# A change to a kernel

A Trainium2 kernel in raw Bass for eight cores. Each change is traced through the code before it is run; then its result is given, and at the end why.

## The inputs

From the reference program:

~~~python
D_MODEL = 2048
BATCH = 4
SEQ = 2048
DEPTH = 1
GRID_W = 64
CTX_LEN = 256
HEAD_DIM = 128
N_Q_HEADS = 12
N_KV_HEADS = 4
Q_PER_KV = N_Q_HEADS // N_KV_HEADS
N_FOURIER_GROUPS = 4
FOURIER_GROUP_DIM = 128
ATTN_WIDTH = N_Q_HEADS * HEAD_DIM
KV_WIDTH = N_KV_HEADS * HEAD_DIM
FOURIER_WIDTH = N_FOURIER_GROUPS * FOURIER_GROUP_DIM
IN_WIDTH = ATTN_WIDTH + 2 * KV_WIDTH + FOURIER_WIDTH
MIX_WIDTH = ATTN_WIDTH + FOURIER_WIDTH
D_FF = 4 * D_MODEL
Q_BLOCK = 128
ROPE_THETA = 10000.0
ROPE_AXIS_DIM = HEAD_DIM // 2
N_MOD = 6
EPS = 1e-6
kernel_name = "hybrid_gqa_fourier_dit_prefix_layer"
def setup_inputs(seed: int = 0) -> dict:
    key = jax.random.key(seed)
    ks = jax.random.split(key, 16)
    f32 = jnp.float32
    n = lambda k, shape, s: jax.random.normal(k, shape, f32) * s
    return {
        "x": n(ks[0], (BATCH, SEQ, D_MODEL), 1.0),
        "c": n(ks[1], (BATCH, D_MODEL), 1.0),
        "ctx": n(ks[2], (BATCH, CTX_LEN, D_MODEL), 1.0),
        "c_ctx": n(ks[3], (D_MODEL,), 1.0),
        "w_ada": n(ks[4], (DEPTH, D_MODEL, N_MOD * D_MODEL), D_MODEL ** -0.5),
        "b_ada": n(ks[5], (DEPTH, N_MOD * D_MODEL), 0.02),
        "norm1_g": 1.0 + n(ks[6], (DEPTH, D_MODEL), 0.02),
        "w_in": n(ks[7], (DEPTH, D_MODEL, IN_WIDTH), D_MODEL ** -0.5),
        "q_norm_g": 1.0 + n(ks[8], (DEPTH, HEAD_DIM), 0.02),
        "k_norm_g": 1.0 + n(ks[9], (DEPTH, HEAD_DIM), 0.02),
        "w_fourier": n(ks[10], (DEPTH, N_FOURIER_GROUPS, FOURIER_GROUP_DIM, FOURIER_GROUP_DIM), FOURIER_GROUP_DIM ** -0.5),
        "w_out": n(ks[11], (DEPTH, MIX_WIDTH, D_MODEL), MIX_WIDTH ** -0.5),
        "norm2_g": 1.0 + n(ks[12], (DEPTH, D_MODEL), 0.02),
        "w_mlp1": n(ks[13], (DEPTH, D_MODEL, D_FF), D_MODEL ** -0.5),
        "w_mlp2": n(ks[14], (DEPTH, D_FF, D_MODEL), D_FF ** -0.5),
        "final_norm_g": 1.0 + n(ks[15], (D_MODEL,), 0.02),
    }
~~~

## The kernel

This version passes the check below. Parts that the changes do not touch are left out, as marked.

~~~python
import numpy as np
from contextlib import ExitStack
import concourse.bass as bass
import concourse.mybir as mybir
from concourse.bass_utils import run_bass_kernel_spmd
F32 = mybir.dt.float32
BF16 = mybir.dt.bfloat16
ALU = mybir.AluOpType
AF = mybir.ActivationFunctionType
AX = mybir.AxisListType
D = 2048
SEQ = 2048
BATCH = 4
CTX = 256
NOWN = 1024
HD = 128
NQH = 12
NKV = 4
DFF = 8192
EPS = 1e-6
NKEY = 2304
KB = 1024
ARENA_BYTES = 207 * KB + 768
SCALE = float(HD) ** -0.5
GH = NQH // NKV
NT = 18
NB = 16
NPAIR = 9
NUNIT = 32
NSTEP = NUNIT * NPAIR
NQK = 42
QKU = [(t, 3) for t in range(NT)] + [(t, cb) for cb in range(3) for t in range(8)]
ADAORD = (2, 3, 5)
NADA = 73
def rope_no(u):
    return u if u < 16 else u - 2
def pool_adds(u):
    return u + 1 if u < 16 else 16 if u < 18 else u - 1
def ada_ticks():
    out = []
    for m in ADAORD:
        out += [('mm', m, kc) for kc in range(16)] + [('row', m, 0)]
        if m == 3:
            out += [('sel', m, 0)]
        else:
            for jb in range(4):
                out += [('bc', m, jb), ('add', m, jb)]
            out += [('nil', m, 0)]
    return out
def four_ticks():
    out = [('w', n, g, 0) for n in range(2) for g in range(4)]
    for hq in range(2):
        for g in range(4):
            out += [('f', hq, g, c) for c in range(4)] + [('x', hq, g, 0)] + [('s', hq, g, c) for c in range(4)]
            out += [('o', hq, g, 0), ('o', hq, g, 1)]
    return out
# ... lines 57 to 105 left out
def build_program():
    nc = bass.Bass("TRN2", target_bir_lowering=False)
    def din(name, shape, dt=F32):
        return nc.dram_tensor(name, list(shape), dt, kind="ExternalInput").ap()
# ... lines 110 to 118 left out
    w_in = din("w_in", [D, 3072])
# ... lines 120 to 134 left out
    out_d = nc.dram_tensor("out", [NOWN, D], F32, kind="ExternalOutput").ap()
    with ExitStack() as st:
        arena = st.enter_context(nc.sbuf_tensor("arena", [128, ARENA_BYTES // 4], F32))
        psum = st.enter_context(nc.psum_tensor("psum", [128, 4096], F32))
        def AV(off, nbytes, dt=F32):
            off, nbytes = int(off), int(nbytes)
            assert off % 4 == 0 and nbytes % 4 == 0 and off + nbytes <= ARENA_BYTES, (off, nbytes)
            a = arena[:, off // 4:(off + nbytes) // 4]
            if dt == BF16:
                a = a.bitcast(BF16)
            return a
        def PS(bank):
            return psum[:, bank * 512:(bank + 1) * 512]
        def PSB(bank):
            return psum[:, bank * 512:(bank + 1) * 512].bitcast(BF16)
# ... lines 150 to 155 left out
        STP = AV(o, 1024, BF16).rearrange("p (k m) -> p k m", k=16); o += 1024
# ... lines 157 to 165 left out
        WB = [AV(base, 16 * KB, BF16).rearrange("p (k n) -> p k n", k=16), AV(base + 16 * KB, 16 * KB, BF16).rearrange("p (k n) -> p k n", k=16)]
# ... lines 167 to 169 left out
        VW = 130
# ... lines 171 to 176 left out
        PQ = AV(P0, 8 * KB, BF16).rearrange("p (v c n) -> p v c n", v=2, c=4)
        hT = AV(H0, 72 * KB, BF16).rearrange("p (t k n) -> p t k n", t=NT, k=16)
        XT = [AV(QT0 + i * 8 * KB, 8 * KB) for i in range(4)]
        XN = [AV(o_, 4 * KB, BF16) for o_ in (QT0 + 32 * KB, QT0 + 36 * KB, P0, P0 + 4 * KB)]
        JUNK1 = AV(T0 + 16 * KB, 4 * KB, BF16)
        MODROW1 = AV(QT0 + 40 * KB, 2 * KB)
        VT = [AV(QT0 + ((i + 4) % 8) * 4 * KB, 4 * KB, BF16).rearrange("p (k n) -> p k n", k=16) for i in range(8)]
        UF = [AV(QT0 + 32 * KB + i * 2 * KB, 2 * KB) for i in range(3)]
        ADA1 = [AV(o_, 8 * KB, BF16).rearrange("p (a n) -> p a n", a=2) for o_ in (T0, T0 + 8 * KB, P0 + 8 * KB)]
        ADAK = [AV(QT0 + i * 8 * KB, 8 * KB, BF16).rearrange("p (a n) -> p a n", a=2) for i in (2, 0, 1)]
        ADA2 = [AV(base + i * 8 * KB, 8 * KB, BF16).rearrange("p (a n) -> p a n", a=2) for i in (2, 3, 0, 1)]
        SHB = AV(P0 + 8 * KB, 4 * KB, BF16).rearrange("p (k n) -> p k n", k=16)
        RV = AV(T0, 2 * KB)
        KHI = AV(QT0 + 32 * KB, KB, BF16)
        KROW = AV(P0 + 13 * KB, KB, BF16)
        ONE2 = AV(T0 + 20 * KB, 512, BF16).rearrange("p (a n) -> p a n", a=2)
        sgn = AV(T0 + 20 * KB + 512, 4)
        EXT = AV(P0 + 12 * KB, KB, BF16)[0:3, :]
        UFX = AV(QT0 + 38 * KB, 2 * KB)[0:1, :]
        MODROWK = AV(P0 + 14 * KB, 2 * KB)
        VROW = MODROWK
        SQ = AV(T0, 2 * KB)
        RA = [AV(T0 + 2 * KB + i * 2 * KB, 2 * KB) for i in range(2)]
        RB = [AV(T0 + 6 * KB + i * 2 * KB, 2 * KB) for i in range(2)]
        XB = [AV(T0 + 10 * KB + i * KB, KB, BF16) for i in range(3)]
        ROPE = [AV(T0 + 13 * KB + i * KB, KB).rearrange("p (a n) -> p a n", a=2) for i in range(7)]
        mixT = AV(H0, 32 * KB, BF16).rearrange("p (k n) -> p k n", k=16)
        FT = AV(H0 + 32 * KB, 16 * KB, BF16).rearrange("p (c a n) -> p c a n", c=4, a=2)
        PT = [AV(H0 + 48 * KB + i * 1536, 1536, BF16).rearrange("p (c n) -> p c n", c=2) for i in range(4)]
        ON = [AV(H0 + 54 * KB + i * 768, 768, BF16) for i in range(2)]
        ABT = [AV(H0 + 56 * KB + i * 2 * KB, 2 * KB, BF16).rearrange("p (a n) -> p a n", a=2) for i in range(2)]
# ... lines 208 to 212 left out
        SELR = AV(H0 + 67 * KB, 2 * KB).rearrange("p (j n) -> p j n", j=4)
        ALT = AV(H0 + 69 * KB, 2 * KB, BF16)[0:3, :]
        ACC = [AV(P0, 8 * KB), AV(P0 + 8 * KB, 8 * KB)] + [AV(QT0 + t * 8 * KB, 8 * KB) for t in range(6)]
        E0 = QT0 + 48 * KB
        assert E0 + 12 * KB <= P0
        WOF = AV(H0 + 32 * KB, 16 * KB, BF16).rearrange("p (k n) -> p k n", k=16)
        GT1 = AV(T0 + 4 * KB, 8 * KB)
        GT2 = AV(T0 + 12 * KB, 8 * KB)
        TMPE = [AV(E0 + i * 2 * KB, 2 * KB) for i in range(4)]
# ... lines 222 to 228 left out
        RSC = [AV(H0 + 56 * KB + i * 2 * KB, 2 * KB) for i in range(4)]
        FGB = AV(base, 8 * KB)
        JH = AV(base + 8 * KB, 4 * KB, BF16)
        def st3(n):
            return (n % 32) * 3
        def st12(u):
            return 96 + (u % 13) * 12
        def col(c):
            return stat[:, c:c + 1]
        x3 = lambda ap: ap.rearrange("p (h d) -> p h d", h=4)
        x5 = lambda ap: ap.rearrange("p (h a f d) -> p h a f d", h=4, a=2, f=2)
        def sem(name):
            return st.enter_context(nc.semaphore(name))
# ... lines 242 to 244 left out
        l_adk = [sem('l_adk%d' % i) for i in range(3)]
# ... lines 246 to 255 left out
        p_ada1, d_mrow, p_sel, d_modc, d_gs = sem('p_ada1'), sem('d_mrow'), sem('p_sel'), sem('d_modc'), sem('d_gs')
        p_v, a_vev = sem('p_v'), sem('a_vev')
        d_fold, p_u, a_uf, d_pq = sem('d_fold'), sem('p_u'), sem('a_uf'), sem('d_pq')
        d_shb, p_shk, d_krow = sem('d_shb'), sem('p_shk'), sem('d_krow')
        d_sh, a_sh = sem('d_sh'), sem('a_sh')
        p_qk, a_qst, d_qred, a_ra, d_qrb, d_qcos, d_qctx = (sem('p_qk'), sem('a_qst'), sem('d_qred'), sem('a_ra'), sem('d_qrb'), sem('d_qcos'), sem('d_qctx'))
        g_rope, g_xb, p_qfl, a_qev = sem('g_rope'), sem('g_xb'), sem('p_qfl'), sem('a_qev')
        p_adk, p_vp, d_vrow = sem('p_adk'), sem('p_vp'), sem('d_vrow')
# ... lines 264 to 270 left out
        SHIFT_TICKS = (16, 17)
        U_TICKS = (1, 3, 5, 7)
        NOPEN = 6
        WU_XN = (6, 9, 12, 14)
        FP = ((0, 2), (1, 3), (4, 6), (5, 7))
        UF_DONE = (2, 3, 5, 6)
        ACT_KC = (1, 3, 5, 7, 9, 11, 13, 15)
        DVE_KC = (0, 2, 4, 6, 8, 10, 12, 14)
        LATE_FLIPS = {6: (0,), 7: (1,), 8: (2,), 9: (3, 4, 5), 10: (6,), 11: (7, 8)}
        PIECE_AT = {1: 3, 2: 4, 4: 5, 7: 6, 10: 7}
        K4_TICKS = [0] * 6 + [2 if t in (6, 16) else 1 for t in range(6, NT)]
        def ada1_need(m, p):
            return 16 * ((0 if m == 1 else (3, 3, 2)[p % 3]) + p // 3 + 1)
        def bank_u(n):
            return (18 + n) % 4
        def bank_qk(u):
            return (2 + u) % 4 if u < 4 else u if u < NOPEN else u % 4
        def bank_s(k):
            return 2 - 2 * (k % 2)
        def bank_flip(v):
            return 6 if v == 0 else 4 + (v + 1) % 3
        def a_item(b, j, tg):
            return 8 * b + (4 * tg + j if b == 0 else 2 * j + tg)
        def b7_full(m, a):
            return {2: 3 + a, 3: 7, 5: 8 + a}[m]
        def norm_ahead(t):
            return ((3,), (), (4,), (5,), (6, 7), (8, 9))[t] if t < 6 else (t + 4,) if t + 4 < NT else ()
        def flip_ahead(t):
            return ((2,), (), (3,), (4,), (5,), (6, 7))[t] if t < 6 else (t + 2,) if t + 2 < NT else ()
        def flips_behind(u):
            return LATE_FLIPS[u] if u < 12 else (u - 3,)
        def xt_done(t):
            return 16 * (t // 4 + 1)
        def pe_modulation(e, m, kc, bank, slots, p):
            for jb in range(4):
                ins = e.matmul(PS(bank)[32 * jb:32 * jb + 32, :], lhsT=STP[:, kc, :], rhs=slots[p % len(slots)][:, kc % 2, jb * 512:(jb + 1) * 512],
                               start=kc == 0, stop=kc == 15, skip_group_check=True)
            return ins
        def pe_select(e, bank, row):
            for q in range(4):
                ins = e.matmul(PS(bank)[:, q * 8:(q + 1) * 8], lhsT=row[:, q * 128:(q + 1) * 128], rhs=sel8, start=True, stop=True)
            return ins
        def pe_flip_x(e, t, b0):
            e.wait_ge(d_xn, t + 1)
            for half in range(2):
                if t == 2:
                    e.wait_ge(d_xev, half + 1)
                if t > 2:
                    e.wait_ge(d_xev, 2 * (t - 1) + half + 1)
                for k8 in range(8):
                    kc = half * 8 + k8
                    ins = e.transpose(out=PSB(b0 + half)[:, k8 * 128:(k8 + 1) * 128], in_=XN[t % 4][:, kc * 128:(kc + 1) * 128], identity=ident)
                ins.then_inc(p_xfl, 1)
        def pe_ada1(e, m, kc):
            if kc % 2 == 0:
                e.wait_ge(l_ada[(kc // 2) % 3], ada1_need(m, kc // 2))
            if kc == 0 and m == 0:
                e.wait_ge(d_modc, 1)
            ins = pe_modulation(e, m, kc, 7, ADA1, kc // 2)
            if kc % 2 or kc == 15:
                ins.then_inc(p_ada1, 1)
        def pe_tokens(e):
# ... lines 333 to 338 left out
            for kc in (14, 15):
                pe_ada1(e, 1, kc)
            e.wait_ge(d_mrow, 1)
            e.wait_ge(l_cst, 80)
            pe_select(e, 7, MODROW1).then_inc(p_sel, 1)
            kc = 0
            for t in range(NT):
# ... lines 346 to 372 left out
        def pe_fourier_input(e):
            kc = 4
            for c, pair in enumerate(FP):
                for a, i in enumerate(pair):
                    n = 2 * c + a
                    pe_project_u(e, i, n)
                    if n in U_TICKS:
                        pe_ada1(e, 0, kc)
                        pe_ada1(e, 0, kc + 1)
                        kc += 2
        def pe_qk_flip(e, u, bank):
            if u in (16, 17):
                e.wait_ge(d_qctx, u - 15)
            else:
                e.wait_ge(g_xb, pool_adds(u))
            for h in range(4):
                ins = e.transpose(out=PSB(bank)[:, h * 128:(h + 1) * 128], in_=XB[u % 3][:, h * 128:(h + 1) * 128], identity=ident)
            return ins
        def pe_adk(e, tick):
            if tick < 16:
                if tick % 2 == 0:
                    e.wait_ge(l_adk[(tick // 2) % 3], 16 * (tick // 6 + 1))
                if tick == 0:
                    e.wait_ge(d_modc, 2)
                ins = pe_modulation(e, 4, tick, 7, ADAK, tick // 2)
                if tick % 2:
                    ins.then_inc(p_adk, 1)
            elif tick == 17:
                e.wait_ge(d_mrow, 3)
                pe_select(e, 7, MODROWK).then_inc(p_sel, 1)
        def pe_qk_unit(e, u, t, slot, ending):
            for k in range(16):
                ins = e.matmul(PS(bank_qk(u)), lhsT=hT[:, t, k, :], rhs=WB[slot][:, k, :], start=k == 0, stop=ending and k == 15)
            if ending:
                ins.then_inc(p_qk, 1)
        def pe_k_row(e, u, t):
            e.matmul(PS(bank_qk(u)), lhsT=ONE2[:, 1 if t >= 16 else 0, :], rhs=KROW, start=False, stop=True).then_inc(p_qk, 1)
        def pe_shift_rows(e):
            for k in range(16):
                e.matmul(PS(6)[0:64, :], lhsT=SHB[:, k, 0:64], rhs=WB[1][:, k, :], start=k == 0, stop=k == 15, skip_group_check=True)
                ins = e.matmul(PS(6)[64:128, :], lhsT=SHB[:, k, 64:128], rhs=WB[0][:, k, :], start=k == 0, stop=k == 15, skip_group_check=True)
            ins.then_inc(p_shk, 1)
        def pe_value_row(e):
            e.wait_ge(d_shb, 5)
            e.wait_ge(l_wb[0], 64)
            e.wait_ge(d_modc, 3)
            for k in range(16):
                ins = e.matmul(PS(7), lhsT=SHB[:, k, :], rhs=WB[0][:, k, :], start=k == 0, stop=k == 15)
            ins.then_inc(p_vp, 1)
        def pe_k_first(e):
            e.wait_ge(l_wb[0], 32)
            for u in range(NOPEN):
                if u == 0:
                    e.wait_ge(a_uf, 5)
                elif u == 1:
                    e.wait_ge(d_pq, 7)
                elif u == 2:
                    e.wait_ge(a_uf, 6)
                elif u == 3:
                    e.wait_ge(d_pq, 9)
                pe_qk_unit(e, u, u, 0, False)
                if u == 2:
                    pe_ada1(e, 0, 12)
                    pe_ada1(e, 0, 13)
                if u == 4:
                    pe_ada1(e, 0, 14)
                    pe_ada1(e, 0, 15)
            e.wait_ge(d_mrow, 2)
            pe_select(e, 7, MODROW1).then_inc(p_sel, 1)
            e.wait_ge(d_shb, 4)
            pe_shift_rows(e)
            pe_adk(e, 0)
            pe_adk(e, 1)
            e.wait_ge(d_krow, 2)
            for u in range(NOPEN):
                pe_k_row(e, u, u)
        def pe_qk(e):
            pe_k_first(e)
            tick = 2
            for u, (t, cb) in enumerate(QKU):
                if u < NOPEN:
                    continue
                slot = (0, 1, 0, 1)[0 if cb == 3 else cb + 1]
                if cb < 3 and t == 0:
                    e.wait_ge(l_wb[slot], (80, 48, 96)[cb])
                if u == NT:
                    e.wait_ge(d_sh, 8)
                    e.wait_ge(a_sh, 8)
                e.wait_ge(a_ra, u - 5 if u < 10 else u - 3)
                pe_qk_unit(e, u, t, slot, cb < 3)
                if cb == 3:
                    pe_k_row(e, u, t)
                for v in flips_behind(u):
                    if v == 0:
                        e.wait_ge(d_krow, 4)
                    if v == 1:
                        e.wait_ge(a_qev, 1)
                    if v == 2 or v == 3:
                        e.wait_ge(a_ra, v + 3)
                    if v >= 4:
                        e.wait_ge(a_qev, v - 2)
                    pe_qk_flip(e, v, bank_flip(v)).then_inc(p_qfl, 1)
                for _ in range(K4_TICKS[t] if cb == 3 else 1 if cb == 0 and t >= 1 else 0):
                    pe_adk(e, tick)
                    tick += 1
        def pe_scores(e, k):
            ui, pr = divmod(k, NPAIR)
            qt, kh = divmod(ui, NKV)
            b0 = bank_s(k)
            if k == 0:
                e.wait_ge(a_ra, NQK - 2)
                e.wait_ge(a_qev, NT + 1)
            if k == 1:
                e.wait_ge(a_ra, NQK)
                e.wait_ge(a_qev, NQK - 3)
            if k >= 2:
                e.wait_ge(a_pt, k - 1)
            if pr == 0 and qt >= 5:
                e.wait_ge(d_b6, qt - 4)
            for i in range(2):
                ch = pr * 2 + i
                ins = e.matmul(PS(b0 + i)[:, 0:GH * 128].rearrange("p (g n) -> p g n", g=GH), lhsT=kT[:, kh, ch * 128:(ch + 1) * 128],
                               rhs=qT[:, kh * GH:(kh + 1) * GH, qt * 128:(qt + 1) * 128], start=True, stop=True)
            ins.then_inc(p_s, 1)
# ... lines 497 to 510 left out
        def pe_ada2(e, what, m, a, t7):
# ... lines 512 to 520 left out
            elif what == 'sel':
                e.wait_ge(d_b7, t7)
                pe_select(e, 7, MODROW2).then_inc(p_b7, 1)
            elif what == 'bc':
                e.wait_ge(d_b7, t7)
                e.wait_ge(l_selr, 16)
                e.matmul(PS(7), lhsT=SELR[:, a, :], rhs=MODROW2, start=True, stop=True).then_inc(p_b7, 1)
        def pe_fourier(e, what, x, g, c, t6):
            if what == 'w':
# ... lines 530 to 553 left out
        def pe_attention_flip(e, ui, t6):
            e.wait_ge(d_b6, t6)
            e.wait_ge(d_on, 2 * ui + 2)
            for g in range(GH):
                ins = e.transpose(out=PSB(6)[:, g * 128:(g + 1) * 128], in_=ON[ui % 2][:, g * 128:(g + 1) * 128], identity=ident)
            ins.then_inc(p_b6, 1)
# ... lines 560 to 679 left out
        def act_root(e, src, c, k, chain, junk):
            e.activation(out=junk, in_=src, func=AF.Square, accum_out=col(c)).then_inc(chain, 1)
            e.wait_ge(chain, 3 * k + 1)
            e.activation(out=col(c + 1), in_=col(c), func=AF.Ln, scale=1.0 / D, bias=EPS).then_inc(chain, 1)
            e.wait_ge(chain, 3 * k + 2)
            e.activation(out=col(c + 2), in_=col(c + 1), func=AF.Exp, scale=-0.5).then_inc(chain, 1)
        def act_norm_x(e, t):
            e.wait_ge(l_xt[t % 4], xt_done(t))
            act_root(e, XT[t % 4], st3(t), t, a_xst, JUNK1)
        def act_v(e, t):
            e.wait_ge(p_v, t + 1)
            e.copy(out=V1[:, t, :, 0:128], in_=PS(t % 4).rearrange("p (h d) -> p h d", h=NKV)).then_inc(a_vev, 1)
        def act_tokens(e):
# ... lines 693 to 703 left out
            act_v(e, NT - 1)
        def act_shift(e, kc):
            v = hT[:, 0:8, kc, :]
            e.activation(out=v, in_=v, func=AF.Identity, bias=modcol[:, 0, kc, 0:1], scale=1.0).then_inc(a_sh, 1)
        def act_fourier_input(e):
            for c in range(4):
                n = 2 * c
                if c == 0:
                    e.wait_ge(p_xfl, 36)
                    e.wait_ge(l_cst, 80)
                e.wait_ge(p_u, n + 1)
                if c >= 2:
                    e.wait_ge(d_pq, (3, 5)[c - 2])
                e.copy(out=UF[c % 2], in_=PS(bank_u(n))).then_inc(a_uf, 1)
                if c % 2 == 0:
                    e.mul(out=UF[2], in_=PS(bank_u(n)), mul=fcol[:, c * 4 + 2:c * 4 + 3]).then_inc(a_uf, 1)
        def act_qk_scale(e, u):
            c, ra = st12(u), RA[u % 2]
            e.wait_ge(a_qst, 3 * u + 3)
            if u >= 2:
                e.wait_ge(g_xb, pool_adds(u - 2))
            if u in (18, 19):
                e.wait_ge(d_qctx, u - 17)
            for h in range(4):
                ins = e.activation(out=ra[:, h * 128:(h + 1) * 128], in_=PS(bank_qk(u))[:, h * 128:(h + 1) * 128], func=AF.Copy, scale=col(c + 8 + h))
            ins.then_inc(a_ra, 1)
        def act_qk(e):
            for u, (t, cb) in enumerate(QKU):
                c = st12(u)
                e.wait_ge(p_qk, u + 1)
                if u == 0:
                    e.wait_ge(d_modc, 2)
                if u >= 1:
                    e.wait_ge(d_qred, u)
# ... lines 738 to 740 left out
                if u >= 3:
                    v = u - 3
                    tv, cv = QKU[v]
                    e.wait_ge(p_qfl, v + 1)
                    if v == 0:
                        e.wait_ge(d_krow, 4)
                        e.wait_ge(p_u, 8)
                    if v == NT:
                        e.wait_ge(p_adk, 8)
                    dst = kT[:, :, tv * 128:(tv + 1) * 128] if cv == 3 else qT[:, cv * 4:(cv + 1) * 4, tv * 128:(tv + 1) * 128]
                    e.copy(out=dst, in_=PSB(bank_flip(v))[:, 0:512].rearrange("p (h n) -> p h n", h=4)).then_inc(a_qev, 1)
                e.wait_ge(d_qred, u + 1)
                e.activation(out=stat[:, c + 4:c + 8], in_=stat[:, c:c + 4], func=AF.Ln, scale=1.0 / HD, bias=EPS).then_inc(a_qst, 1)
                e.wait_ge(a_qst, 3 * u + 2)
                e.activation(out=stat[:, c + 8:c + 12], in_=stat[:, c + 4:c + 8], func=AF.Exp, scale=-0.5).then_inc(a_qst, 1)
                if 5 <= u < 13:
                    e.wait_ge(p_qk, 8)
                    act_shift(e, ACT_KC[u - 5])
            act_qk_scale(e, NQK - 1)
        def act_attention(e):
            for k in range(NSTEP):
                b0 = bank_s(k)
                e.wait_ge(p_s, k + 1)
                if k >= 4:
                    e.wait_ge(p_pv, k - 3)
                src = psum[:, b0 * 512:(b0 + 2) * 512].rearrange("p (c n) -> p c n", c=2)[:, :, 0:GH * 128]
                e.activation(out=PT[k % 4], in_=src, func=AF.Exp, scale=SCALE).then_inc(a_pt, 1)
        def act_n2flip(e, g, kps):
            for kp in kps:
                kc = kp * 2 + 1
                e.wait_ge(p_n2, 8 * g + kp + 1)
                e.wait_ge(d_n2e, 8 * g + kp + 1)
                e.activation(out=h2T[:, kc, g * 512:(g + 1) * 512], in_=PSB(4 + kp % 4)[:, 512:1024], func=AF.Identity,
                             scale=gs[:, 2, kc:kc + 1], bias=modcol[:, 3, kc, 0:1]).then_inc(a_n2e, 1)
# ... lines 775 to 809 left out
        def act_square(e, t, lo, hi, quarter, c, done):
            e.wait_ge(d_bacc, 2 * (16 * (NB - 2) + 2 * t) + quarter + (2 if lo == 0 else 1))
            if done:
                e.wait_ge(a_fs, done)
            e.activation(out=JH[:, lo:hi], in_=ACC[t][:, lo:hi], func=AF.Square, accum_out=col(c)).then_inc(a_fs, 1)
# ... lines 815 to 855 left out
        def dve_norm_x(e, t):
            c = st3(t)
            e.wait_ge(a_xst, 3 * t + 3)
            if t >= 4:
                e.wait_ge(p_xfl, 2 * (t - 4) + 2)
            e.tensor_scalar(out=XN[t % 4], in0=XT[t % 4], scalar1=col(c + 2), scalar2=None, op0=ALU.mult).then_inc(d_xn, 1)
        def dve_flip_x(e, t, b0):
            k = 1 if t >= 16 else 0
            for half in range(2):
                e.wait_ge(p_xfl, 2 * t + half + 1)
                e.tensor_tensor(out=hT[:, t, half * 8:(half + 1) * 8, :], in0=PSB(b0 + half).rearrange("p (k n) -> p k n", k=8),
                                in1=gs[:, k, half * 8:(half + 1) * 8].unsqueeze(2).to_broadcast([128, 8, 128]), op=ALU.mult).then_inc(d_xev, 1)
        def dve_columns(e, m, bank, done):
            e.tensor_tensor(out=modcol[:, m].rearrange("p (j q) r -> p q j r", q=4), in0=PS(bank)[:, 0:32].rearrange("p (q j r) -> p q j r", q=4, j=4),
                            in1=bcol[:, m].rearrange("p (j q) -> p q j", q=4).unsqueeze(3).to_broadcast([128, 4, 4, 2]), op=ALU.add).then_inc(done, 1)
        def dve_gs(e, k, m, r, gcol):
            e.scalar_tensor_tensor(out=gs[:, k, :], in0=modcol[:, m, :, r], scalar=1.0, in1=gcol, op0=ALU.add, op1=ALU.mult).then_inc(d_gs, 1)
# ... lines 873 to 902 left out
        def dve_fold(e, i):
            t = (i // 4) * 8 + i % 4
            e.scalar_tensor_tensor(out=VT[i], in0=hT[:, t + 4], scalar=fcol[:, 16:17],
                                   in1=hT[:, t], op0=ALU.mult, op1=ALU.add).then_inc(d_fold, 1)
        def dve_shift(e, kc):
            v = hT[:, 0:8, kc, :]
            e.tensor_scalar(out=v, in0=v, scalar1=modcol[:, 0, kc, 0:1], scalar2=None, op0=ALU.add).then_inc(d_sh, 1)
        def dve_fourier_input(e):
            e.wait_ge(d_xn, NT)
            e.wait_ge(d_xev, 2 * NT)
            dve_fold(e, 0)
            dve_fold(e, 2)
            for c, (n_, m_) in enumerate(FP):
# ... lines 916 to 921 left out
                for v in range(2):
                    ucur = UF[2] if v == 1 and c % 2 == 0 else UF[c % 2]
                    e.scalar_tensor_tensor(out=PQ[:, v, c, :], in0=PS(bank), scalar=fcol[:, c * 4 + v:c * 4 + v + 1], in1=ucur,
                                           op0=ALU.mult, op1=ALU.add).then_inc(d_pq, 1)
                if c == 0:
                    e.tensor_copy(out=UFX, in_=PS(bank)[0:1, :]).then_inc(d_pq, 1)
        def dve_k_first(e):
            e.wait_ge(p_ada1, 14)
            e.memset(SHB, 0.0).then_inc(d_shb, 1)
            e.wait_ge(p_ada1, 16)
            e.tensor_copy(out=MODROW1, in_=PS(7)).then_inc(d_mrow, 1)
            e.wait_ge(p_sel, 2)
            dve_columns(e, 0, 7, d_modc)
            e.wait_ge(d_modc, 2)
            e.wait_ge(d_shb, 1)
            e.tensor_copy(out=SHB[:, :, 0:3], in_=modcol[:, 0, :, 0:1].to_broadcast([128, 16, 3])).then_inc(d_shb, 1)
            e.tensor_copy(out=SHB[:, :, 64:66], in_=modcol[:, 0, :, 0:1].to_broadcast([128, 16, 2])).then_inc(d_shb, 1)
            e.tensor_copy(out=SHB[:, :, 96:98], in_=modcol[:, 0, :, 1:2].to_broadcast([128, 16, 2])).then_inc(d_shb, 1)
            e.wait_ge(p_shk, 1)
            e.wait_ge(d_pq, 9)
            e.tensor_copy(out=KHI, in_=PS(6)).then_inc(d_krow, 1)
            e.wait_ge(d_krow, 1)
            e.wait_ge(d_init, 7)
            e.scalar_tensor_tensor(out=KROW, in0=KHI, scalar=sgn, in1=PS(6), op0=ALU.mult, op1=ALU.add).then_inc(d_krow, 1)
            e.scalar_tensor_tensor(out=EXT, in0=KHI[0:3, :], scalar=sgn[0:3, :], in1=PS(6)[0:3, :], op0=ALU.mult, op1=ALU.add).then_inc(d_krow, 1)
            e.wait_ge(d_krow, 3)
            e.tensor_copy(out=EXT[0:1, :], in_=UFX).then_inc(d_krow, 1)
        def dve_qk_two(e, u):
            t, cb = QKU[u]
            ra, rb, xb = RA[u % 2], RB[u % 2], XB[u % 3]
            e.wait_ge(a_ra, u + 1)
            if t < 16:
                r = rope_no(u)
                rope = ROPE[r % 7]
                sin4 = rope[:, 1, :].rearrange("p (a f d) -> p a f d", a=2, f=2)
                e.wait_ge(g_rope, r + 1)
                if u >= 2:
                    e.wait_ge(g_xb, pool_adds(u - 2))
                for f in range(2):
                    e.tensor_tensor(out=x5(rb)[:, :, :, f, :], in0=x5(ra)[:, :, :, 1 - f, :], in1=sin4[:, :, f, :].unsqueeze(1).to_broadcast([128, 4, 2, 32]),
                                    op=ALU.mult).then_inc(d_qrb, 1)
                e.wait_ge(d_qrb, 2 * r + 2)
                e.tensor_tensor(out=x3(ra), in0=x3(ra), in1=rope[:, 0, :].unsqueeze(1).to_broadcast([128, 4, 128]), op=ALU.mult).then_inc(d_qcos, 1)
            else:
                e.wait_ge(p_qfl, u - 2)
                e.wait_ge(l_qkg, 16)
                e.tensor_tensor(out=x3(xb), in0=x3(ra), in1=qkg[:, 2, :].unsqueeze(1).to_broadcast([128, 4, 128]), op=ALU.mult).then_inc(d_qctx, 1)
        def dve_qk(e):
            dve_k_first(e)
            tick = 2
            for u, (t, cb) in enumerate(QKU):
                c = st12(u)
                e.wait_ge(a_qst, 3 * u + 1)
                e.tensor_reduce(out=stat[:, c:c + 4], in_=x3(SQ), axis=AX.X, op=ALU.add).then_inc(d_qred, 1)
                if u >= 1:
                    dve_qk_two(e, u - 1)
                if 5 <= u < 13:
                    e.wait_ge(p_qk, 8)
                    dve_shift(e, DVE_KC[u - 5])
                for _ in range(K4_TICKS[t] if cb == 3 else 1 if cb == 0 and t >= 1 else 0):
                    if tick == 16:
                        e.wait_ge(p_adk, 8)
                        e.tensor_copy(out=MODROWK, in_=PS(7)).then_inc(d_mrow, 1)
                    if tick == 17:
                        e.wait_ge(p_sel, 3)
                        dve_columns(e, 4, 7, d_modc)
                    tick += 1
                if cb == 0 and t == 5:
                    e.wait_ge(d_modc, 3)
                    dve_gs(e, 2, 4, 0, g2col)
                    e.tensor_tensor(out=dcol, in0=modcol[:, 0, :, 1], in1=modcol[:, 0, :, 0], op=ALU.subtract).then_inc(d_gs, 1)
                    e.wait_ge(d_gs, 4)
                    e.tensor_copy(out=SHB[:, :, 32:33], in_=dcol.unsqueeze(2)).then_inc(d_shb, 1)
            dve_qk_two(e, NQK - 1)
            e.wait_ge(p_vp, 1)
            e.tensor_copy(out=VROW, in_=PS(7)).then_inc(d_vrow, 1)
        def dve_attention(e):
            for k in range(NSTEP):
                for it, t6, t7 in PLAN[k]:
# ... lines 1001 to 1013 left out
                    elif it[0] == 'ada':
# ... lines 1015 to 1021 left out
                        elif what == 'add':
                            g = (GT1 if m == 2 else GT2)[:, a * 512:(a + 1) * 512]
                            e.wait_ge(p_b7, b7_full(m, a))
                            e.wait_ge(l_gt[0 if m == 2 else 1], 16)
                            e.tensor_tensor(out=g, in0=PS(7), in1=g, op=ALU.add).then_inc(d_b7, 1)
                    elif it[0] == 'four':
                        what, x, g, c = it[1:]
# ... lines 1029 to 1055 left out
        def dve_n2flip(e, g, kps):
            for kp in kps:
                kc = kp * 2
                e.wait_ge(p_n2, 8 * g + kp + 1)
                e.tensor_scalar(out=h2T[:, kc, g * 512:(g + 1) * 512], in0=PSB(4 + kp % 4)[:, 0:512], scalar1=gs[:, 2, kc:kc + 1],
                                scalar2=modcol[:, 3, kc, 0:1], op0=ALU.mult, op1=ALU.add).then_inc(d_n2e, 1)
        def dve_n2x(e, t):
            e.wait_ge(a_n2, 3 * t + 3)
            e.tensor_scalar(out=XN2[t % 4], in0=ACC[t], scalar1=col(st3(50 + t) + 2), scalar2=None, op0=ALU.mult).then_inc(d_n2x, 1)
# ... lines 1065 to 1090 left out
        def dve_down(e, idx, t, cp):
            b0 = 4 + (idx % 2) * 2
            for ci in range(2):
                cb = cp * 2 + ci
                ca = slice(cb * 512, (cb + 1) * 512)
                e.wait_ge(p_b, 2 * idx + ci + 1)
                if idx < 16:
                    e.wait_ge(d_oacc, 64)
                else:
                    e.wait_ge(d_bacc, 2 * (idx - 16) + ci + 1)
                e.tensor_tensor(out=ACC[t][:, ca], in0=PS(b0 + ci), in1=ACC[t][:, ca], op=ALU.add).then_inc(d_bacc, 1)
        def dve_finish(e, t, lo, hi):
            e.wait_ge(a_fs, 5 * t + 5 if t < 7 else 42)
            if t == 0 and lo == 0:
                e.wait_ge(l_fg, 16)
            e.scalar_tensor_tensor(out=ACC[t][:, lo:hi], in0=ACC[t][:, lo:hi], scalar=col(st3(58 + 2 * t) + 2), in1=FGB[:, lo:hi],
                                   op0=ALU.mult, op1=ALU.mult).then_inc(d_fin, 1)
        def dve_mlp(e):
# ... lines 1109 to 1122 left out
            dve_finish(e, 7, 1536, 2048)
        def pool_w(e, s, src):
            e.dma_start(out=WB[s], in_=src.rearrange("(k p) n -> p k n", p=128)).then_inc(l_wb[s], 16)
        def pool_ada(e, m, p, slot, done):
            e.dma_start(out=slot, in_=w_ada[p * 256:p * 256 + 256, m * D:(m + 1) * D].rearrange("(a p) n -> p a n", p=128)).then_inc(done, 16)
        def pool_tokens(e):
            e.dma_start(out=ident, in_=ident_d[:, :]).then_inc(l_ident, 16)
# ... lines 1130 to 1134 left out
            for q in range(4):
                e.wait_ge(d_xn, WU_XN[q])
                e.dma_start(out=WB[1][:, q * 4:(q + 1) * 4, :], in_=w_in[q * 512:(q + 1) * 512, 5 * 512:6 * 512].rearrange("(k p) n -> p k n", p=128)).then_inc(l_wb[1], 16)
            for p in range(8):
                e.wait_ge(p_ada1, (7, 8, 6)[p] if p < 3 else 8 + p - 2)
                if p == 0:
                    e.wait_ge(d_xn, 15)
                if p == 6:
                    e.wait_ge(p_v, NT)
                    pool_w(e, 0, w_in[:, 3 * 512:4 * 512])
                pool_ada(e, 0, p, ADA1[p % 3], l_ada[p % 3])
        def pool_gains(e, u):
            if u < NQK and QKU[u][0] < 16:
                r, gi = rope_no(u), 2 if QKU[u][1] == 3 else 0
                if r == 0:
                    e.wait_ge(l_qkg, 16)
                e.wait_ge(l_rope[r % 7], 16 * (r // 7 + 1))
                e.tensor_tensor(out=ROPE[r % 7], in0=ROPE[r % 7], in1=qkg[:, gi:gi + 2, :], op=ALU.mult).then_inc(g_rope, 1)
        def pool_xb(e, u):
            if QKU[u][0] < 16:
                e.wait_ge(d_qcos, rope_no(u) + 1)
                if u >= 3:
                    e.wait_ge(p_qfl, u - 2)
                e.tensor_tensor(out=XB[u % 3], in0=RA[u % 2], in1=RB[u % 2], op=ALU.add).then_inc(g_xb, 1)
        def pool_qk(e):
            for p in range(3):
                e.wait_ge(p_u, (3, 7, 8)[p])
                pool_ada(e, 4, p, ADAK[p], l_adk[p])
            for u, (t, cb) in enumerate(QKU):
                if u == 0:
                    pool_gains(e, 0)
                    pool_gains(e, 1)
                pool_gains(e, u + 2)
                if u >= 1:
                    pool_xb(e, u - 1)
                if u in PIECE_AT:
                    p = PIECE_AT[u]
                    e.wait_ge(p_adk, p - 2)
                    pool_ada(e, 4, p, ADAK[p % 3], l_adk[p % 3])
                if u == 3:
                    e.wait_ge(p_shk, 1)
                    pool_w(e, 1, w_in[:, 0:512])
                if u == NT - 1:
                    e.wait_ge(p_qk, NT)
                    pool_w(e, 0, w_in[:, 512:1024])
                    e.dma_start(out=FT, in_=dft_d.rearrange("(c p) a n -> p c a n", p=128)).then_inc(l_ft, 16)
                    e.dma_start(out=ALT, in_=alt_d[:, :]).then_inc(l_alt, 16)
                if t == 7 and cb == 0:
                    e.wait_ge(p_qk, NT + 8)
                    pool_w(e, 1, w_in[:, 1024:1536])
                if t == 7 and cb == 1:
                    e.wait_ge(p_qk, NT + 16)
                    pool_w(e, 0, w_in[:, 4 * 512:5 * 512])
            pool_xb(e, NQK - 1)
        def pool_attention(e):
            for p in range(4):
                if p == 0:
                    e.wait_ge(p_qk, NQK)
                if p == 2:
                    e.wait_ge(p_vp, 1)
# ... lines 1195 to 1205 left out
        def pool_w2(e, b):
            r0 = b * 512
            if b % 2 == 0:
                e.dma_start(out=W2S0, in_=w2[r0:r0 + 512, :].rearrange("(a p) n -> p a n", p=128)).then_inc(l_w2[0], 16)
            else:
                e.dma_start(out=W2S1, in_=w2[r0:r0 + 384, :].rearrange("(a p) n -> p a n", p=128)).then_inc(l_w2[1], 16)
                e.dma_start(out=W2C[1][3], in_=w2[r0 + 384:r0 + 512, :]).then_inc(l_w2[1], 16)
        def pool_gate(e, b):
            e.wait_ge(l_w2[b % 2], (16, 32)[b % 2] * (b // 2 + 1))
            for j in range(4):
                e.tensor_tensor(out=W2C[b % 2][j], in0=W2C[b % 2][j], in1=GT2, op=ALU.mult).then_inc(g_w2, 1)
        def pool_mlp(e):
            e.wait_ge(p_adb, 24)
# ... lines 1219 to 1248 left out
        def sp_x(e, t):
            src = x_own[t * 128:(t + 1) * 128, :] if t < 8 else x_oth[(t - 8) * 128:(t - 7) * 128, :] if t < 16 else ctx_in[(t - 16) * 128:(t - 15) * 128, :]
            if t >= 4:
                e.wait_ge(d_xn, t - 3)
            e.dma_start(out=XT[t % 4], in_=src).then_inc(l_xt[t % 4], 16)
# ... lines 1254 to 1318 left out
            def _(e):
                pe_tokens(e)
                pe_fourier_input(e)
                pe_qk(e)
                pe_attention(e)
                pe_output(e)
                pe_mlp(e)
            @block.scalar
            def _(e):
                act_tokens(e)
                act_fourier_input(e)
                act_qk(e)
                act_attention(e)
                act_output(e)
                act_mlp(e)
            @block.vector
            def _(e):
                dve_tokens(e)
                dve_fourier_input(e)
                dve_qk(e)
                dve_attention(e)
                dve_output(e)
                dve_mlp(e)
            @block.gpsimd
            def _(e):
                pool_tokens(e)
                pool_qk(e)
                pool_attention(e)
                pool_mlp(e)
            @block.sync
            def _(e):
                sp_tokens(e)
                sp_rope(e)
                sp_attention(e)
                sp_mlp(e)
    return nc
def _order(half):
    cls = []
    for q in range(2):
        n = np.arange(q, 512, 2)
        m = np.where(n == 0, 512, 1024 - n)
        cls.append(np.concatenate([n, m, n + 1024, m + 1024]))
    return cls[half], cls[1 - half]
def _own_order(half):
    return _order(half)[0]
_CONST_CACHE = {}
# ... lines 1365 to 1378 left out
    for half in range(2):
# ... lines 1380 to 1412 left out
_PROG = {}
def _in_maps(x, c, ctx, c_ctx, w_ada, b_ada, norm1_g, w_in, q_norm_g, k_norm_g, w_fourier,
             w_out, norm2_g, w_mlp1, w_mlp2, final_norm_g):
    K = _consts()
    f = np.float32
    A = lambda a: np.ascontiguousarray(np.asarray(a, dtype=f))
# ... lines 1419 to 1427 left out
        w_in=A(w_in[0]), qkg=A(np.broadcast_to(gains[None], (128, 4, 128))),
# ... lines 1429 to 1434 left out
        b, half = core // 2, core % 2
# ... lines 1436 to 1446 left out
def kernel(**inputs):
    if 'nc' not in _PROG:
        _PROG['nc'] = build_program()
    nc = _PROG['nc']
    maps = _in_maps(**inputs)
    res = run_bass_kernel_spmd(nc, maps, core_ids=list(range(8)))
    out = np.zeros((BATCH, SEQ, D), np.float32)
    for core in range(8):
        b, half = core // 2, core % 2
        out[b, _own_order(half)] = res.results[core]["out"]
    return out
~~~

## The check

Each version is built for the chip and then run in the instruction-level simulator with its race detector on. The run must end, and the outputs must be finite and agree with the reference within bounds. A version can fail by a data race, a semaphore race, a deadlock, NaN or inf, wrong values, a read of memory that it has not written, or a refusal by the build. The simulator fills memory that was never written with NaN and refuses most reads of bytes that still belong to an earlier tile.

## Change 1, to the kernel above

~~~diff
--- before.py
+++ after.py
@@ -274,21 +274,23 @@
         WU_XN = (6, 9, 12, 14)
         FP = ((0, 2), (1, 3), (4, 6), (5, 7))
         UF_DONE = (2, 3, 5, 6)
-        ACT_KC = (1, 3, 5, 7, 9, 11, 13, 15)
-        DVE_KC = (0, 2, 4, 6, 8, 10, 12, 14)
-        LATE_FLIPS = {6: (0,), 7: (1,), 8: (2,), 9: (3, 4, 5), 10: (6,), 11: (7, 8)}
-        PIECE_AT = {1: 3, 2: 4, 4: 5, 7: 6, 10: 7}
-        K4_TICKS = [0] * 6 + [2 if t in (6, 16) else 1 for t in range(6, NT)]
+        ACT_KC = (1, 3, 5, 7, 9, 11)
+        DVE_KC = (0, 2, 4, 6, 8, 10, 12, 13, 14, 15)
+        DVE_SHIFTS = {6: 2, 7: 2, 8: 2, 9: 2, 10: 1, 11: 1}
+        MID_FLIPS = {9: (2,), 10: (3,), 13: (7,), 17: (12,), 18: (13,), 19: (15,)}
+        LATE_FLIPS = {6: (), 7: (0,), 8: (1,), 9: (), 10: (4,), 11: (5,), 12: (6,), 13: (8,), 14: (9,), 15: (10,), 16: (11,), 17: (), 18: (14,), 19: (16,), 20: (17,)}
+        PIECES_AT = {0: (3, 4, 5), 6: (6,), 9: (7,)}
+        QK_BANKS = [2, 3, 0, 1, 4, 5] + [(2, 3, 0, 1, 4)[i % 5] for i in range(20)] + [u % 4 for u in range(26, NQK)]
         def ada1_need(m, p):
             return 16 * ((0 if m == 1 else (3, 3, 2)[p % 3]) + p // 3 + 1)
         def bank_u(n):
             return (18 + n) % 4
         def bank_qk(u):
-            return (2 + u) % 4 if u < 4 else u if u < NOPEN else u % 4
+            return QK_BANKS[u]
         def bank_s(k):
             return 2 - 2 * (k % 2)
         def bank_flip(v):
-            return 6 if v == 0 else 4 + (v + 1) % 3
+            return 7 if v < 3 else 7 - 2 * (v % 2) if v < 23 else 4 + v % 2
         def a_item(b, j, tg):
             return 8 * b + (4 * tg + j if b == 0 else 2 * j + tg)
         def b7_full(m, a):
@@ -298,7 +300,11 @@
         def flip_ahead(t):
             return ((2,), (), (3,), (4,), (5,), (6, 7))[t] if t < 6 else (t + 2,) if t + 2 < NT else ()
         def flips_behind(u):
-            return LATE_FLIPS[u] if u < 12 else (u - 3,)
+            return LATE_FLIPS[u] if u < 21 else (u - 3,)
+        def k_ticks(u):
+            return 1 if 7 <= u < 18 or u == 20 else 0
+        def bank_taken(u):
+            return max(v for v in range(u) if QK_BANKS[v] == QK_BANKS[u])
         def xt_done(t):
             return 16 * (t // 4 + 1)
         def pe_modulation(e, m, kc, bank, slots, p):
@@ -381,6 +387,14 @@
                         pe_ada1(e, 0, kc + 1)
                         kc += 2
         def pe_qk_flip(e, u, bank):
+            if u == 0:
+                e.wait_ge(d_krow, 5)
+            elif u < 3:
+                e.wait_ge(a_qev, u)
+            elif u in (3, 24):
+                e.wait_ge(a_ra, (6, 26)[u // 24])
+            elif u < NQK - 3:
+                e.wait_ge(a_qev, u - 1)
             if u in (16, 17):
                 e.wait_ge(d_qctx, u - 15)
             else:
@@ -392,25 +406,21 @@
             if tick < 16:
                 if tick % 2 == 0:
                     e.wait_ge(l_adk[(tick // 2) % 3], 16 * (tick // 6 + 1))
-                if tick == 0:
-                    e.wait_ge(d_modc, 2)
-                ins = pe_modulation(e, 4, tick, 7, ADAK, tick // 2)
+                ins = pe_modulation(e, 4, tick, 6, ADAK, tick // 2)
                 if tick % 2:
                     ins.then_inc(p_adk, 1)
             elif tick == 17:
                 e.wait_ge(d_mrow, 3)
-                pe_select(e, 7, MODROWK).then_inc(p_sel, 1)
-        def pe_qk_unit(e, u, t, slot, ending):
-            for k in range(16):
+                pe_select(e, 6, MODROWK).then_inc(p_sel, 1)
+        def pe_qk_half(e, u, t, slot, half, ending):
+            for k in range(half * 8, half * 8 + 8):
                 ins = e.matmul(PS(bank_qk(u)), lhsT=hT[:, t, k, :], rhs=WB[slot][:, k, :], start=k == 0, stop=ending and k == 15)
-            if ending:
-                ins.then_inc(p_qk, 1)
+            return ins
         def pe_k_row(e, u, t):
             e.matmul(PS(bank_qk(u)), lhsT=ONE2[:, 1 if t >= 16 else 0, :], rhs=KROW, start=False, stop=True).then_inc(p_qk, 1)
-        def pe_shift_rows(e):
+        def pe_shift_row(e, slot):
             for k in range(16):
-                e.matmul(PS(6)[0:64, :], lhsT=SHB[:, k, 0:64], rhs=WB[1][:, k, :], start=k == 0, stop=k == 15, skip_group_check=True)
-                ins = e.matmul(PS(6)[64:128, :], lhsT=SHB[:, k, 64:128], rhs=WB[0][:, k, :], start=k == 0, stop=k == 15, skip_group_check=True)
+                ins = e.matmul(PS(7), lhsT=SHB[:, k, :], rhs=WB[slot][:, k, :], start=k == 0, stop=k == 15)
             ins.then_inc(p_shk, 1)
         def pe_value_row(e):
             e.wait_ge(d_shb, 5)
@@ -430,7 +440,8 @@
                     e.wait_ge(a_uf, 6)
                 elif u == 3:
                     e.wait_ge(d_pq, 9)
-                pe_qk_unit(e, u, u, 0, False)
+                pe_qk_half(e, u, u, 0, 0, False)
+                pe_qk_half(e, u, u, 0, 1, False)
                 if u == 2:
                     pe_ada1(e, 0, 12)
                     pe_ada1(e, 0, 13)
@@ -439,16 +450,19 @@
                     pe_ada1(e, 0, 15)
             e.wait_ge(d_mrow, 2)
             pe_select(e, 7, MODROW1).then_inc(p_sel, 1)
+            for tick in range(4):
+                pe_adk(e, tick)
             e.wait_ge(d_shb, 4)
-            pe_shift_rows(e)
-            pe_adk(e, 0)
-            pe_adk(e, 1)
+            pe_shift_row(e, 0)
+            pe_adk(e, 4)
+            pe_adk(e, 5)
             e.wait_ge(d_krow, 2)
             for u in range(NOPEN):
                 pe_k_row(e, u, u)
+            pe_shift_row(e, 1)
         def pe_qk(e):
             pe_k_first(e)
-            tick = 2
+            tick = 6
             for u, (t, cb) in enumerate(QKU):
                 if u < NOPEN:
                     continue
@@ -456,25 +470,23 @@
                 if cb < 3 and t == 0:
                     e.wait_ge(l_wb[slot], (80, 48, 96)[cb])
                 if u == NT:
-                    e.wait_ge(d_sh, 8)
-                    e.wait_ge(a_sh, 8)
-                e.wait_ge(a_ra, u - 5 if u < 10 else u - 3)
-                pe_qk_unit(e, u, t, slot, cb < 3)
+                    e.wait_ge(d_sh, 10)
+                    e.wait_ge(a_sh, 6)
+                e.wait_ge(a_ra, bank_taken(u) + 1)
+                for half in range(2):
+                    ins = pe_qk_half(e, u, t, slot, half, cb < 3)
+                    if half == 1 and cb < 3:
+                        ins.then_inc(p_qk, 1)
+                    if half == 0:
+                        for v in MID_FLIPS.get(u, ()):
+                            pe_qk_flip(e, v, bank_flip(v)).then_inc(p_qfl, 1)
                 if cb == 3:
                     pe_k_row(e, u, t)
-                for v in flips_behind(u):
-                    if v == 0:
-                        e.wait_ge(d_krow, 4)
-                    if v == 1:
-                        e.wait_ge(a_qev, 1)
-                    if v == 2 or v == 3:
-                        e.wait_ge(a_ra, v + 3)
-                    if v >= 4:
-                        e.wait_ge(a_qev, v - 2)
-                    pe_qk_flip(e, v, bank_flip(v)).then_inc(p_qfl, 1)
-                for _ in range(K4_TICKS[t] if cb == 3 else 1 if cb == 0 and t >= 1 else 0):
+                for _ in range(k_ticks(u)):
                     pe_adk(e, tick)
                     tick += 1
+                for v in flips_behind(u):
+                    pe_qk_flip(e, v, bank_flip(v)).then_inc(p_qfl, 1)
         def pe_scores(e, k):
             ui, pr = divmod(k, NPAIR)
             qt, kh = divmod(ui, NKV)
@@ -743,7 +755,7 @@
                     tv, cv = QKU[v]
                     e.wait_ge(p_qfl, v + 1)
                     if v == 0:
-                        e.wait_ge(d_krow, 4)
+                        e.wait_ge(d_krow, 5)
                         e.wait_ge(p_u, 8)
                     if v == NT:
                         e.wait_ge(p_adk, 8)
@@ -753,9 +765,8 @@
                 e.activation(out=stat[:, c + 4:c + 8], in_=stat[:, c:c + 4], func=AF.Ln, scale=1.0 / HD, bias=EPS).then_inc(a_qst, 1)
                 e.wait_ge(a_qst, 3 * u + 2)
                 e.activation(out=stat[:, c + 8:c + 12], in_=stat[:, c + 4:c + 8], func=AF.Exp, scale=-0.5).then_inc(a_qst, 1)
-                if 5 <= u < 13:
-                    e.wait_ge(p_qk, 8)
-                    act_shift(e, ACT_KC[u - 5])
+                if 8 <= u < 14:
+                    act_shift(e, ACT_KC[u - 8])
             act_qk_scale(e, NQK - 1)
         def act_attention(e):
             for k in range(NSTEP):
@@ -939,12 +950,17 @@
             e.tensor_copy(out=SHB[:, :, 96:98], in_=modcol[:, 0, :, 1:2].to_broadcast([128, 16, 2])).then_inc(d_shb, 1)
             e.wait_ge(p_shk, 1)
             e.wait_ge(d_pq, 9)
-            e.tensor_copy(out=KHI, in_=PS(6)).then_inc(d_krow, 1)
+            e.tensor_copy(out=KHI, in_=PS(7)).then_inc(d_krow, 1)
             e.wait_ge(d_krow, 1)
             e.wait_ge(d_init, 7)
-            e.scalar_tensor_tensor(out=KROW, in0=KHI, scalar=sgn, in1=PS(6), op0=ALU.mult, op1=ALU.add).then_inc(d_krow, 1)
-            e.scalar_tensor_tensor(out=EXT, in0=KHI[0:3, :], scalar=sgn[0:3, :], in1=PS(6)[0:3, :], op0=ALU.mult, op1=ALU.add).then_inc(d_krow, 1)
+            e.scalar_tensor_tensor(out=KROW, in0=KHI, scalar=sgn, in1=PS(7), op0=ALU.mult, op1=ALU.add).then_inc(d_krow, 1)
+        def dve_fourier_row(e):
+            e.wait_ge(p_shk, 2)
+            e.wait_ge(d_krow, 2)
+            e.tensor_copy(out=KHI, in_=PS(7)).then_inc(d_krow, 1)
             e.wait_ge(d_krow, 3)
+            e.scalar_tensor_tensor(out=EXT, in0=KHI[0:3, :], scalar=sgn[0:3, :], in1=PS(7)[0:3, :], op0=ALU.mult, op1=ALU.add).then_inc(d_krow, 1)
+            e.wait_ge(d_krow, 4)
             e.tensor_copy(out=EXT[0:1, :], in_=UFX).then_inc(d_krow, 1)
         def dve_qk_two(e, u):
             t, cb = QKU[u]
@@ -968,23 +984,27 @@
                 e.tensor_tensor(out=x3(xb), in0=x3(ra), in1=qkg[:, 2, :].unsqueeze(1).to_broadcast([128, 4, 128]), op=ALU.mult).then_inc(d_qctx, 1)
         def dve_qk(e):
             dve_k_first(e)
-            tick = 2
+            tick = 6
+            shifts = 0
             for u, (t, cb) in enumerate(QKU):
                 c = st12(u)
                 e.wait_ge(a_qst, 3 * u + 1)
                 e.tensor_reduce(out=stat[:, c:c + 4], in_=x3(SQ), axis=AX.X, op=ALU.add).then_inc(d_qred, 1)
                 if u >= 1:
                     dve_qk_two(e, u - 1)
-                if 5 <= u < 13:
+                if u == 1:
+                    dve_fourier_row(e)
+                for _ in range(DVE_SHIFTS.get(u, 0)):
                     e.wait_ge(p_qk, 8)
-                    dve_shift(e, DVE_KC[u - 5])
-                for _ in range(K4_TICKS[t] if cb == 3 else 1 if cb == 0 and t >= 1 else 0):
+                    dve_shift(e, DVE_KC[shifts])
+                    shifts += 1
+                for _ in range(k_ticks(u)):
                     if tick == 16:
                         e.wait_ge(p_adk, 8)
-                        e.tensor_copy(out=MODROWK, in_=PS(7)).then_inc(d_mrow, 1)
+                        e.tensor_copy(out=MODROWK, in_=PS(6)).then_inc(d_mrow, 1)
                     if tick == 17:
                         e.wait_ge(p_sel, 3)
-                        dve_columns(e, 4, 7, d_modc)
+                        dve_columns(e, 4, 6, d_modc)
                     tick += 1
                 if cb == 0 and t == 5:
                     e.wait_ge(d_modc, 3)
@@ -1164,16 +1184,15 @@
                 if u == 0:
                     pool_gains(e, 0)
                     pool_gains(e, 1)
+                for p in PIECES_AT.get(u, ()):
+                    e.wait_ge(p_adk, p - 2)
+                    pool_ada(e, 4, p, ADAK[p % 3], l_adk[p % 3])
+                if u == 1:
+                    e.wait_ge(p_shk, 2)
+                    pool_w(e, 1, w_in[:, 0:512])
                 pool_gains(e, u + 2)
                 if u >= 1:
                     pool_xb(e, u - 1)
-                if u in PIECE_AT:
-                    p = PIECE_AT[u]
-                    e.wait_ge(p_adk, p - 2)
-                    pool_ada(e, 4, p, ADAK[p % 3], l_adk[p % 3])
-                if u == 3:
-                    e.wait_ge(p_shk, 1)
-                    pool_w(e, 1, w_in[:, 0:512])
                 if u == NT - 1:
                     e.wait_ge(p_qk, NT)
                     pool_w(e, 0, w_in[:, 512:1024])
~~~

### Trace

1. Hunks in order.
   - Constants: shift split 6/10; flip schedules MID_FLIPS and LATE_FLIPS; PIECES_AT; QK_BANKS; bank_qk, bank_flip.
   - flips_behind: bound 12 becomes 21; k_ticks, bank_taken: new helpers.
   - pe_qk_flip: takes over the waits on d_krow, a_qev, a_ra.
   - pe_adk: bank 7 becomes bank 6; the d_modc wait goes.
   - Units are split into halves; pe_shift_row writes all of bank 7, once per slot.
   - pe_k_first: six ticks early, two shift rows. pe_qk: a_ra by bank, mid flips, tick before late flips.
   - ACT: d_krow 5; shifts at u 8 to 13. DVE: bank 7 rows, dve_fourier_row, shifts at u 6 to 11, MODROWK from bank 6.
   - Pool: pieces 3 to 5 at u=0, 6 at u=6, 7 at u=9; WB[1] reload at u=1 after p_shk 2.

2. Unit banks. u0..5 are 2,3,0,1,4,5. u6..25 cycle 2,3,0,1,4 (u10=4, u25=4). u26 is 26%4=2, u41=1; the length is 6+20+16=42. `e.wait_ge(a_ra, bank_taken(u) + 1)`: u6 waits 1, u10 waits 5, u11 waits 7, u26 waits 22 (unit 21), u29 waits 25, u30 waits 27. Each names the previous owner, and a_ra rises on that owner's last scale read. Reuse is closed.

3. Flip banks: v0..2 use 7; v3..22 odd 5, even 7; v23 on odd 5, even 4. Does each flip find its bank read out?
   - v0 waits d_krow 5; v1 and v2 wait a_qev 1 and 2.
   - v3 enters bank 5 after unit 5: a_ra 6. v4 waits a_qev 3, so v2 is out.
   - v23 waits a_qev 22, so v21 is out. v24 takes bank 4 after unit 25: a_ra 26. v25 waits 24, v26 waits 25.
   All agree. Flips 39 to 41 get no wait here. Their calls lie in left-out attention lines, and pe_qk_flip takes the bank as an argument, so their bank is not guessed.

4. Flip order against p_qfl counts. The sequence is 0(u7), 1(u8), 2(u9 mid), 3(u10 mid), 4(u10), 5, 6, 7(u13 mid), 8(u13), 9, 10, 11(u16), 12(u17 mid), 13(u18 mid), 14(u18), 15(u19 mid), 16(u19), 17(u20), 18(u21). It is ascending and complete, so `p_qfl, v + 1` means flip v.

5. Shift rows. Is bank 7 free? pe_select 2 fills it, dve_columns reads it, DVE waits d_modc 2 before the SHB copies, and PE waits d_shb 4 before pe_shift_row(0). The second row follows PE's wait d_krow 2, raised by the KROW instruction, the last reader of the first. dve_fourier_row waits p_shk 2; KHI is rewritten after d_krow 2, EXT after 3, its row 0 after 4, and flip 0 waits 5. Every link is closed.

6. Values. Slot 0 holds w_in columns 1536:2048, so rows 64 on give the K shift as before. Rows 0..2 of KROW now hold a K product where a Fourier product stood. Those rows were nonzero in KROW before too, so the ONE2 constant had to ignore them; its writer is left out. Slot 1 gives EXT rows 0..2 the same Fourier product. The whole 128-row bank is written, so nothing unwritten is read.

7. Bank 6 for adk. The first write follows `e.wait_ge(d_mrow, 2)`, which DVE raises after dve_fourier_input waited d_xev 36 and its own reads. The dropped d_modc wait guarded bank 7 only. Tick 17 waits d_mrow 3 before select overwrites the bank. Each quadrant gets its own start; the Trainium skill's PSUM page says start bits clear per bank and quadrant, so the four groups do not disturb each other.

8. Ticks: 0..5 early, then u7..u17 run 6..16, and u20 runs 17. DVE uses the same k_ticks: MODROWK at u17, columns at u20, ahead of d_modc 3 at u23. Tick 6 needs l_adk[0] 32 (piece 3), tick 12 needs 48 (piece 6), tick 14 needs l_adk[1] 48 (piece 7). Piece p waits p_adk p-2, the end of piece p-3. Slots agree.

9. Could Pool's early waits cycle? At u=0 it waits p_adk 1..3; ticks 0..5 need only pieces 0..2, issued before the loop, and DVE's d_shb. At u=1 it waits p_shk 2, which needs d_krow 2 from DVE, with no Pool add involved. At u=6 it waits p_adk 4 (tick 7, PE u=8). PE u8 needs a_ra 3, hence xb(0), and flip 0, hence xb(0) also; both precede. xb(4) waits flip 1, which PE issues after tick 7. At u=9 it waits p_adk 5 (tick 9, u=10); u10 needs a_ra 6 and flip 3, hence xb(3). No cycle.

10. Could the PE's flips cycle with ACT? The order inside an ACT trip is partly left out.
    - u10 mid flip 3: a_ra 6 is scale 5, after evacuation 2; flip 2 went at u9 mid.
    - u13 mid flip 7: evacuation 5, xb(7) after flip 5 (u11). Behind it, flip 8 needs xb(8), which waits flip 6 (u12).
    - u18: flip 14 needs a_ra 15 and evacuation 12; flip 12 went at u17 mid.
    - u19: flip 16 needs d_qctx 1, a_ra 17, p_qk 18, p_qfl 14; all earlier. Evacuation 14 is in ACT trip 17.
    - u20: flip 17 needs a_ra 18, trip 18. u27: flip 24 needs a_ra 26, scale 25, fed by unit 25.
    None needs a unit not yet issued.

11. Shifts. DVE counts 2+2+2+2+1+1=10 and ACT 6; the two lists cover 0..15 once. DVE waits p_qk 8; ACT at u=8 has waited p_qk 9. PE at u=18 waits d_sh 10 and a_sh 6. ACT's sixth shift is in trip 13, after evacuation 10 (flip 10, u15). Closed.

12. WB[1] reload waits p_shk 2, its last reader. KHI and UFX sit at QT0+32 KB and +38 KB, used until d_krow 5; kT writes begin at v=0, after ACT's wait d_krow 5 there. The ADAK slots under qT are covered by `p_adk, 8`.

13. Handover. pe_scores waits a_ra 40 and 42, and a_qev 39 at k=1, which free banks 0..5 of units and flips to 38. Bank 7's last flip 22 is out once flip 25 waited a_qev 24. Bank 6's columns precede DVE's later reductions, on which a_ra 42 depends.

14. Weighing: no printed line leaves an unordered access or a cycle. The riskiest new access is flip 0 into bank 7 right after the Fourier row, closed by `e.wait_ge(d_krow, 5)`; next is flip 24 into bank 4, closed by a_ra 26. The left-out handling of flips 39 to 41 remains a small doubt. A pass is expected.

Verdict before the run: it passes the check (chance of passing: 83 in 100).

### Result

The version passed the check. It also gave the right result on a Trainium2 chip.

## Why change 1 passed

A near version deadlocked:

~~~text
DeadlockException: Deadlock detected!
simulate(): machine quiescent with 5 timeline(s) still parked — deadlock:
  Core 0: PE is stuck at I-2229 (EventSemaphore, just before kernel.py:403): a_qev (Sem178) is 39 and must be >= 40. Everything found on this core that adds to it has run; ACT I-11994 (TensorCopy, kernel.py:763) is the last in program order.
  Core 0: SP is stuck at I-17000 (EventSemaphore, just before kernel.py:1308): d_on (Sem185) is 0 and must be >= 6. DVE I-14370 (Reciprocal, kernel.py:1068) would add 1, but comes 3 instructions after I-14367, where DVE is stuck; 63 more instructions would add to it.
[cut]
~~~

From that version to this one:

~~~diff
--- before.py
+++ after.py
@@ -394,5 +394,5 @@
             elif u in (3, 24):
                 e.wait_ge(a_ra, (6, 26)[u // 24])
-            else:
+            elif u < NQK - 3:
                 e.wait_ge(a_qev, u - 1)
             if u in (16, 17):
~~~

The place most easily broken is the tail of `pe_qk_flip`. The change moves the flip waits out of `pe_qk` into that function. In `pe_qk` the last flip is 38, since `flips_behind(u)` ends in `(u - 3,)` and the last `u` is 41; flips 39 to 41 come from calls in left-out lines. `act_qk` raises `a_qev` once per trip with `u >= 3`, for `v = u - 3` from 0 to 38: 39 times in all.

The near version's plain `else` made every later flip run `e.wait_ge(a_qev, u - 1)`. Flips 39 and 40 would wait for 38 and 39, which are reached; flip 41 would wait for 40. That is the message: PE finds `a_qev` at 39, needs 40, and everything found that adds to it has run. SP's wait on `d_on` follows, likely through DVE waiting behind PE.

The rule, from code and message: a wait may not ask for more than its semaphore ever gets. `elif u < NQK - 3:` limits the wait to flips up to 38, so its largest value is 37. Before the change the wait stood inside the `pe_qk` loop, where flip 38 asked for 36 and `pe_qk_flip` itself, which the tail calls run, held no wait on `a_qev`.

The trace in hindsight. The forecast was right. Step 3 touched the deciding spot with "Flips 39 to 41 get no wait here", but the trace never counted that `a_qev` stops at 39, so it did not see that the same wait at flip 41, for 40, would hang.

Step 10 is false twice. "xb(7) after flip 5": `e.wait_ge(p_qfl, u - 2)` with u=7 asks for 5, which is flip 4. "xb(8), which waits flip 6": it asks for 6, which is flip 5. The absence of a cycle stands.

Step 3's placing of the tail calls and step 6's reading of ONE2 rested on left-out lines. The pass settles step 14's doubt on flips 39 to 41 for this run.

To carry over. When a wait moves from a loop into a helper that is also called outside that loop, compute its value for the outside calls and compare it with the total that the semaphore ever receives.
